# A change to a kernel

A Trainium2 kernel in Tile for eight cores. Each change is traced through the code before it is run; then its result is given, and at the end why.

## The inputs

From the reference program:

~~~python
D_MODEL = 1024
BATCH = 1
SEQ = 512
DEPTH = 2
N_BRANCH = 4
BRANCH_W = 256
SGU_GROUPS = 4
SGU_GD = BRANCH_W // SGU_GROUPS
SGU_CHUNK = 128
ATT_HEADS = 4
ATT_HD = 64
IDX_HEADS = 8
IDX_HD = 64
TOPK_MAX = 256
QBLOCK = 128
ROPE_THETA = 10000.0
MLSTM_HEADS = 4
MLSTM_HD = 64
MLSTM_CHUNK = 128
CONV_WIDTH = 3
D_FF = 4 * D_MODEL
EPS = 1e-6
SPLIT_SIZES = (
    BRANCH_W, BRANCH_W,
    ATT_HEADS * ATT_HD, ATT_HEADS * ATT_HD, ATT_HEADS * ATT_HD,
    IDX_HEADS * IDX_HD, IDX_HD, IDX_HEADS,
    MLSTM_HEADS * MLSTM_HD, MLSTM_HEADS * MLSTM_HD, MLSTM_HEADS * MLSTM_HD, MLSTM_HEADS * MLSTM_HD,
    MLSTM_HEADS, MLSTM_HEADS,
    BRANCH_W, BRANCH_W, BRANCH_W,
    N_BRANCH * D_MODEL,
)
IN_W = sum(SPLIT_SIZES)
kernel_name = "hybrid_gated_parallel_mixers"
_drawn_inputs = setup_float32
def setup_float32(seed: int = 0) -> dict:
    key = jax.random.key(0)
    ks = jax.random.split(key, 20)
    f32 = jnp.float32
    def nrm(k, shape, scale):
        return jax.random.normal(k, shape, f32) * scale
    def gain(k, shape):
        return 1.0 + 0.02 * jax.random.normal(k, shape, f32)
    f_bias = jnp.linspace(3.0, 6.0, MLSTM_HEADS, dtype=f32)[None, :] + 0.1 * jax.random.normal(ks[11], (DEPTH, MLSTM_HEADS), f32)
    return {
        "x": nrm(ks[0], (BATCH, SEQ, D_MODEL), 1.0),
        "ln_mix": gain(ks[1], (DEPTH, D_MODEL)),
        "w_in": nrm(ks[2], (DEPTH, D_MODEL, IN_W), D_MODEL ** -0.5),
        "sgu_norm": gain(ks[3], (DEPTH, BRANCH_W)),
        "sgu_w": nrm(ks[4], (DEPTH, SGU_GROUPS, SGU_CHUNK, SGU_CHUNK), SGU_CHUNK ** -0.5),
        "sgu_b": gain(ks[5], (DEPTH, SGU_GROUPS, SGU_CHUNK)),
        "q_norm": gain(ks[6], (DEPTH, ATT_HD)),
        "k_norm": gain(ks[7], (DEPTH, ATT_HD)),
        "kidx_norm": gain(ks[8], (DEPTH, IDX_HD)),
        "mlstm_i_bias": nrm(ks[10], (DEPTH, MLSTM_HEADS), 0.1),
        "mlstm_f_bias": f_bias,
        "mlstm_norm": gain(ks[12], (DEPTH, MLSTM_HEADS * MLSTM_HD)),
        "conv_w": nrm(ks[13], (DEPTH, CONV_WIDTH, BRANCH_W), CONV_WIDTH ** -0.5),
        "w_branch": nrm(ks[14], (DEPTH, N_BRANCH, BRANCH_W, D_MODEL), BRANCH_W ** -0.5),
        "w_out": nrm(ks[15], (DEPTH, D_MODEL, D_MODEL), D_MODEL ** -0.5),
        "ln_mlp": gain(ks[16], (DEPTH, D_MODEL)),
        "w_up": nrm(ks[17], (DEPTH, D_MODEL, D_FF), D_MODEL ** -0.5),
        "w_down": nrm(ks[18], (DEPTH, D_FF, D_MODEL), D_FF ** -0.5),
    }
def setup_float32(seed=0):
    import zlib
    import numpy as np
    out = dict(_drawn_inputs(seed))
    spreads = {}
    factors = {'sgu_norm': 8.0,
     'sgu_b': 6.31,
     'q_norm': 8.0,
     'k_norm': 8.0,
     'kidx_norm': 6.444,
     'mlstm_i_bias': 8.0,
     'mlstm_norm': 7.934}
    for name, (base, spread) in spreads.items():
        noise = np.random.default_rng([zlib.crc32(name.encode()), seed]).standard_normal(out[name].shape)
        drawn = base * np.exp(spread * noise) if base else spread * noise
        out[name] = __import__('jax').numpy.asarray(drawn.astype(out[name].dtype))
    for name, factor in factors.items():
        out[name] = (out[name] * factor).astype(out[name].dtype)
    return out
def setup_inputs():
    return {k: jnp.asarray(v).astype(jnp.bfloat16) for k, v in setup_float32(0).items()}
~~~

## The kernel

This version passes the check below. Parts that the changes do not touch are left out, as marked.

~~~python
import numpy as np
import concourse.bass as bass
from concourse import mybir
NC8 = 8
F16 = mybir.dt.float16
BF = mybir.dt.bfloat16
F32 = mybir.dt.float32
I16 = mybir.dt.int16
ACT = mybir.ActivationFunctionType
ALU = mybir.AluOpType
AX = mybir.AxisListType
ALL8 = ("core_a", "core_b", "hbm")
GROUPS = [list(range(8))]
EPS = 1e-6
NEG = -1e30
REPL = -3e38
NBR = 3664
CW = NBR // 8
O_AU, O_AV, O_BQ, O_BK, O_BV, O_QI, O_KI, O_WI = 0, 256, 512, 768, 1024, 1280, 1792, 1856
O_CQ, O_CK, O_CV, O_CO, O_CI, O_CF, O_DB, O_DC, O_DX = 1864, 2120, 2376, 2632, 2888, 2892, 2896, 3152, 3408
def input_shard_spec():
    return {
        "ln_mlp": (None, ALL8),
        "w_branch": (None, None, None, ALL8),
        "w_out": (None, None, ALL8),
        "w_up": (None, None, ALL8),
        "w_down": (None, ALL8, None),
        "sgu_w": (None, None, "hbm", None),
        "sgu_b": (None, None, "hbm"),
    }
def _tables():
# ... lines 32 to 43 left out
    for c in range(8):
# ... lines 45 to 56 left out
        f32[c, :, 306:370] = np.tile(cT, (4, 1))
        f32[c, :, 370:434] = np.tile(np.concatenate([-sT, sT], 0), (2, 1))
        sel = np.zeros((128, 4, 128), np.float32)
        for tt in range(4):
# ... lines 61 to 65 left out
        f16[c, :, 128:256] = np.tile(np.eye(64), (2, 2))
# ... lines 67 to 69 left out
        f16[c, :, 512:576] = np.tile(np.eye(64), (2, 1))
# ... lines 71 to 76 left out
        f16[c, 0:64, 704:832] = np.tile(np.eye(64), (1, 2))
# ... lines 78 to 84 left out
        bias[c, 0:64, 256:512] = np.tile(mb, (1, 4))
        e2 = np.tile(np.eye(64), (1, 2))
# ... lines 87 to 89 left out
def kernel(tc, ins, outs):
    nc = tc.nc
    V, S, G, PE = nc.vector, nc.scalar, nc.gpsimd, nc.tensor
# ... lines 93 to 98 left out
    with contextlib.ExitStack() as st:
        cp = st.enter_context(tc.sbuf_pool(name="const", bufs=1))
        wp = st.enter_context(tc.sbuf_pool(name="wts", bufs=2))
        bp = st.enter_context(tc.sbuf_pool(name="big", bufs=1))
        sp = st.enter_context(tc.sbuf_pool(name="work", bufs=1))
        pb = st.enter_context(tc.psum_pool(name="pbig", bufs=4))
        ps = st.enter_context(tc.psum_pool(name="psml", bufs=4))
        def pbig(shape=(128, 512), dt=F32, name="pbt"):
            return pb.tile(list(shape), dt, name=name, tag="pb")
        def psml(shape, dt=F32, name="pst"):
            return ps.tile(list(shape), dt, name=name, tag="ps")
        pid = nc.sync.partition_id()
        pidv = nc.vector.partition_id()
        idb = cp.tile([128, 128], BF, name="idb")
        idbf = idb[:]
        xf = bp.tile([128, 4, 1024], BF, name="xf", tag="g8", bufs=2)
        lnr = cp.tile([8, 128], BF, name="lnr")
# ... lines 116 to 120 left out
        c32 = cp.tile([128, t32.shape[2]], F32, name="c32")
        c16 = cp.tile([128, t16.shape[2]], F16, name="c16")
        cbf = cp.tile([128, tbf.shape[2]], BF, name="cbf")
# ... lines 124 to 126 left out
        id16, fold16, swap16 = c16[:, 0:128], c16[:, 128:256], c16[:, 256:384]
# ... lines 128 to 135 left out
        onesbf = cp.tile([128, 1], BF, name="onesbf")
        V.memset(onesbf[:], 1.0)
        mhalf = cp.tile([128, 16], F32, name="mhalf")
        G.memset(mhalf[:], -0.5)
        ones128 = cp.tile([128, 128], F16, name="ones128")
        V.memset(ones128[:], 1.0)
        ones128 = ones128[:]
        oh = cp.tile([4, 4, 64], F32, name="oh")
        ones16 = cp.tile([1, 64], BF, name="ones16")
        V.memset(ones16[:], 1.0)
        LW = []
        def alloc_w():
            w = {}
            w["w1"] = wp.tile([128, 8, CW], BF, name="w1", bufs=1)
            w["wq"] = wp.tile([128, 8, 512], BF, name="wq", bufs=1)
            w["wk"] = wp.tile([128, 8, 72], BF, name="wk", bufs=1)
            w["wf"] = wp.tile([128, 8, 8], BF, name="wf")
            w["wg"] = wp.tile([128, 8, 4, 128], BF, name="wg", bufs=1)
            w["wb"] = wp.tile([128, 4, 2, 128], BF, name="wb", bufs=1)
            w["wo"] = wp.tile([128, 8, 128], BF, name="wo", bufs=1)
            w["wu"] = wp.tile([128, 8, 512], BF, name="wu", bufs=1)
            w["wd"] = wp.tile([128, 4, 1024], BF, name="wd", bufs=1)
            w["gx"] = wp.tile([128, 2], BF, name="gx")
            w["gk"] = wp.tile([128, 1], BF, name="gk")
            w["qkg"] = wp.tile([64, 2, 64], BF, name="qkg")
            w["sg"] = wp.tile([64, 256], BF, name="sg", bufs=1)
            w["mn"] = wp.tile([64, 256], BF, name="mn", bufs=1)
            w["cw"] = wp.tile([128, 2, 3], BF, name="cw")
            w["ifb"] = wp.tile([4, 2], BF, name="ifb")
            w["sw"] = wp.tile([64, 4, 128], BF, name="sw", bufs=1)
            w["sbb"] = wp.tile([1, 4, 64], BF, name="sbb")
            return w
        def dep(load, after):
            if after is not None:
                tc.add_manual_dep(load.ins, after.ins.name,
                                  mybir.DependencyInfo(mybir.DependencyClass.Sync, mybir.DependencyReason.DATA))
        def load_tiny(l, after):
            w = LW[l]
            q = nc.sync
            dep(q.dma_start(out=w["ifb"][:, 0:1], in_=ins["mlstm_i_bias"][l].rearrange("(p o) -> p o", o=1)), after)
            dep(q.dma_start(out=w["ifb"][:, 1:2], in_=ins["mlstm_f_bias"][l].rearrange("(p o) -> p o", o=1)), after)
            dep(q.dma_start(out=w["gx"][:, 0:1], in_=ins["ln_mix"][l, bass.ds(pid * 128, 128)].rearrange("(p o) -> p o", o=1)), after)
            dep(q.dma_start(out=w["gx"][:, 1:2], in_=ins["ln_mlp"][l].rearrange("(p o) -> p o", o=1)), after)
# ... lines 179 to 201 left out
        def load_big(l, names, after=None):
# ... lines 203 to 237 left out
            def __init__(self, dsts, sems=None):
                self.cm = tc.collective(replica_groups=GROUPS, shared_outs=dsts, sems=sems or len(dsts))
                self.cc = self.cm.__enter__()
                self.i = 0
            def send(self, dst, src, **kw):
                sem = self.cc.sems[self.i]
                self.i += 1
                inc = self.cc.remote_dma_broadcast_einops(dst, src, remote_sem=sem, **kw)
                self.cc.wait_inc(sem, inc, acquire=[dst])
                return self.cc.last_trigger
            def close(self):
                self.cm.__exit__(None, None, None)
        AG = dict(repeat="R p f -> S p R f")
        def prep0(l):
            w = LW[l]
            gk32 = wp.tile([128, 1], F32, name="gk32")
            G.tensor_scalar(out=gk32[:], in0=w["gk"][:], scalar1=0.125, scalar2=0.0, op0=ALU.mult, op1=ALU.add)
            w["gk32"] = gk32
        def prep0x(l):
            w = LW[l]
            gx32 = wp.tile([128, 3], F32, name="gx32")
            G.tensor_copy(out=gx32[:, 0:2], in_=w["gx"][:])
            G.tensor_scalar(out=gx32[:, 2:3], in0=w["gx"][:, 1:2], scalar1=0.5, scalar2=0.0, op0=ALU.mult, op1=ALU.add)
            w["gx32"] = gx32
            ifb = wp.tile([4, 2], F32, name="ifb32")
            G.tensor_copy(out=ifb[:], in_=w["ifb"][:])
            w["ifb32"] = ifb
        def prep(l):
            w = LW[l]
            wki = wp.tile([128, 8, 128], F16, name="wki", bufs=1)
            wm = wp.tile([128, 8], F32, name="wm", bufs=1)
# ... lines 269 to 276 left out
            wsm = wp.tile([128, 8, 16], BF, name="wsm")
# ... lines 278 to 280 left out
        def prepc(l):
            w = LW[l]
            gk32 = w["gk32"]
            csg = wp.tile([128, 512], F32, name="csg", bufs=1)
            S.activation(out=csg[:], in_=cs16, func=ACT.Copy, scale=gk32[:, 0:1])
            w["csg"] = csg
        def prep2(l):
            w = LW[l]
            cw32 = wp.tile([128, 2, 3], F32, name="cw32")
            G.tensor_copy(out=cw32[:], in_=w["cw"][:])
            w["cw32"] = cw32
            cq = wp.tile([64, 2, 64], F16, name="cq")
            sq = wp.tile([64, 2, 64], F16, name="sq")
# ... lines 294 to 299 left out
        def prepw(l):
            w = LW[l]
            cw32 = w["cw32"]
            cwd = wp.tile([128, 2, 3, 128], F16, name="cwd", bufs=1)
            for a_ in range(2):
                for k_ in range(3):
                    S.activation(out=cwd[:, a_, k_, :], in_=id16, func=ACT.Copy, scale=cw32[:, a_, k_:k_ + 1])
            w["cwd"] = cwd
        def prep2c(l):
            w = LW[l]
            sm = wp.tile([64, 4, 128], F16, name="sm", bufs=1)
            G.tensor_tensor(out=sm[:], in0=w["sw"][:], in1=sgmask.unsqueeze(1).broadcast_to([64, 4, 128]), op=ALU.mult)
            w["sm"] = sm
            mn = wp.tile([64, 256], F32, name="mnh", bufs=1)
            G.tensor_scalar(out=mn[:], in0=w["mn"][:], scalar1=0.5, scalar2=0.0, op0=ALU.mult, op1=ALU.add)
            w["mnh"] = mn
            sb = wp.tile([1, 4, 64], BF, name="sb")
            G.tensor_scalar(out=sb[:], in0=w["sbb"][:], scalar1=0.5, scalar2=0.0, op0=ALU.mult, op1=ALU.add)
            w["sb"] = sb
        def prep2b(l):
            w = LW[l]
            pT = psml([64, 4, 2, 64], F16)
            for g in range(4):
                for h in range(2):
                    PE.transpose(pT[:, g, h, :], w["sm"][:, g, 64 * h:64 * h + 64], id16[0:64, 0:64])
            wT = wp.tile([64, 2, 4, 64], F16, name="wT", bufs=1)
            wtm = wp.tile([64, 4, 64], F16, name="wtm", bufs=1)
            S.activation(out=wT[:, 0], in_=pT[:, :, 0, :], func=ACT.Copy, scale=c32[0:64, 304:305])
            S.activation(out=wtm[:], in_=pT[:, :, 0, :], func=ACT.Copy, scale=c32[0:64, 305:306])
            w["wT"] = wT
            return lambda: V.tensor_tensor(out=wT[:, 1], in0=pT[:, :, 1, :], in1=wtm[:], op=ALU.add)
        def perm(ap, tt):
            return ap[:, 128 * tt:128 * tt + 128]
        def warm(n, pj=None):
            if pj is None:
                pj = psml([128, 512])
            for _ in range(n):
                PE.matmul(pj[:], lhsT=idbf, rhs=cbf[:, 0:512], start=True, stop=True)
            return pj
        def new_x():
            return [bp.tile([128, 8, 256], F16, name="Xh%d" % h) for h in range(2)]
        def new_sta():
            return sp.tile([128, 8, 4], F32, name="sta", bufs=2)
        def new_h(dt, name, **kw):
            return [bp.tile([128, 256], dt, name=name + str(h), **kw) for h in range(2)]
        def send_x(blk, h, X, xg):
            blk.send(X[h][:], xg[h][:], **AG)
        def send_stats(blk, sta, xcur):
            pst = psml([128, 4])
            for h in range(2):
                xq = sp.tile([128, 256], BF, name="xq", bufs=2)
                S.activation(out=xq[:], in_=xcur[h][:], func=ACT.Square)
                for tt in range(2):
                    PE.matmul(pst[:, 2 * h + tt:2 * h + tt + 1], lhsT=perm(xq[:], tt), rhs=onesbf[:], start=True, stop=True)
            sts = sp.tile([128, 4], F32, name="sts", bufs=2)
            V.tensor_copy(out=sts[:], in_=pst[:])
            return blk.send(sta[:], sts[:], **AG)
        def stats(sta, ss=None):
            if ss is None:
                ss = sp.tile([128, 4], F32, name="ss", bufs=2)
                V.tensor_reduce(out=ss[:], in_=sta[:].rearrange("p r t -> p t r"), axis=AX.X, op=ALU.add)
            ms = sp.tile([128, 4], F32, name="ms", bufs=2)
            V.tensor_scalar(out=ms[:], in0=ss[:], scalar1=1.0 / 1024, scalar2=EPS, op0=ALU.mult, op1=ALU.add)
            rs = rsqrt(ms[:], [128, 4], "rs", bufs=2)
            return ms, rs
        def to16(a, shape, name):
            r = sp.tile(shape, F16, name=name, bufs=2)
            V.tensor_copy(out=r[:], in_=a)
            return r
        def mkdiag(vals, n=2):
            dg = sp.tile([128, n, 128], F16, name="dg", bufs=2)
            for tt in range(n):
                V.tensor_scalar(out=dg[:, tt, :], in0=id16, scalar1=vals[:, tt:tt + 1], scalar2=None, op0=ALU.mult)
            return dg
        def rowmm(pr, dg, n=2):
            for tt in range(n):
                PE.matmul(perm(pr, tt), lhsT=ones128, rhs=dg[:, tt, :], start=True, stop=True)
        def rsqrt(ms, shape, name, bufs=1, dt=F32):
            r = sp.tile(shape, dt, name=name, bufs=bufs)
            G.tensor_tensor(out=r[:], in0=ms, in1=mhalf[0:shape[0], 0:shape[1]], op=ALU.pow)
            return r
        ET = mybir.EngineType
        st.enter_context(tc.manual_schedule(engines={ET.PE, ET.DVE, ET.Activation, ET.Pool}))
        M1i = bp.tile([128, 150], I16, name="M1")
        M1 = M1i[:].bitcast(F16)
        R1i = bp.tile([128, 9, 150], I16, name="R1")
        R1 = R1i[:].bitcast(F16)
        R2 = bp.tile([64, 9, 256], F16, name="R2")
        G.memset(R1i[:, 0, :], 0)
        G.memset(R2[:, 0, :], 0.0)
        v1 = bp.tile([64, 4, 65], F16, name="v1")
        G.memset(v1[:], 1.0)
        qbd = bp.tile([128, 2, 2, 64], F16, name="qbd")
        aqbd = bp.tile([128, 2, 2, 64], F16, name="aqbd")
        iqbd = bp.tile([128, 4, 2, 64], F16, name="iqbd")
        cbd = bp.tile([128, 2, 2, 65], F16, name="cbd")
# ... lines 396 to 399 left out
        act0 = cp.tile([128, 1], F32, name="act0")
        S.activation(out=act0[:], in_=onesbf[:], func=ACT.Exp)
        X = new_x()
        ss4 = cp.tile([128, 4], F32, name="ss4")
        xj = bp.tile([128, 4, 512], BF, name="xj", tag="s4")
        def stat0(t):
            S.activation(out=xj[:, 0:2].rearrange("p a b -> p (a b)"), in_=xf[:, t, :], func=ACT.Square, accum_out=ss4[:, t:t + 1])
        pln = psml([128, 8], BF)
        PE.transpose(pln[:], lnr[:], idbf[0:8, 0:8])
        gx8 = cp.tile([128, 8], F32, name="gx8")
        V.tensor_copy(out=gx8[:], in_=pln[:])
# ... lines 411 to 427 left out
        xin = sp.tile([128, 4, 128], BF, name="xin", tag="qkr")
        def own_x():
            px = psml([128, 4, 128], BF)
            for t in range(4):
                PE.transpose(px[:, t, :], xin[:, t, :], idbf)
            for h in range(2):
                S.copy(out=xs[h][:], in_=px[:, 2 * h:2 * h + 2].rearrange("p t c -> p (t c)"))
        for l in range(2):
            w = LW[l]
            Q = bp.tile([64, NBR], F16, name="Q")
            Qr = Q[:].rearrange("p (r f) -> p r f", r=8)
            Vr = bp.tile([128, 4, 256], F16, name="Vr")
            kTa = bp.tile([128, 8, 128], F16, name="kTa")
            YA = bp.tile([128, 8, 384], F16, name="YA", tag="g8", bufs=2)
            YBA = bp.tile([128, 8, 128], F16, name="YBA")
            ba = Block([Qr, Vr[:], R1i[:, 1:9, :], kTa[:], R2[:, 1:9, :], YA[:], YBA[:]])
            rss = []
            def rs_t(tt):
                return rss[0][:, tt:tt + 1]
            Psend = bp.tile([128, 4, CW], F16, name="Psend", tag="s4")
            pps = {}
            def proj(tt, k0=0, k1=8):
                if k0 == 0:
                    pps[tt] = pbig()
                pp = pps[tt]
                for k in range(k0, k1):
                    PE.matmul(pp[:, 0:CW], lhsT=perm(X[tt // 2][:, k, :], tt % 2), rhs=w["w1"][:, k, :], start=(k == 0), stop=(k == 7))
            def pevac(tt):
                S.activation(out=Psend[:, tt, :], in_=pps[tt][:, 0:CW], func=ACT.Copy, scale=rs_t(tt))
            pki = [pbig([128, 256]), pbig([128, 256])]
            Xo = bp.tile([128, 8, 64], F16, name="Xo")
            sqk = [sp.tile([64, 256], BF, name="sqk%d" % h) for h in range(2)]
            kit = sp.tile([128, 512], F16, name="kit", tag="gth")
# ... lines 461 to 467 left out
            def keys():
                for h in range(2):
                    V.tensor_tensor(out=kit[:, 256 * h:256 * h + 256], in0=pki[h][:], in1=w["csg"][:, 256 * h:256 * h + 256], op=ALU.mult)
                    S.activation(out=sqk[h][:], in_=pki[h][0:64, :], func=ACT.Square)
# ... lines 472 to 475 left out
            vm = sp.tile([128, 4], F32, name="vm")
            V.tensor_scalar(out=vm[:], in0=ms[:], scalar1=EPS, scalar2=None, op0=ALU.mult)
            if l == 1:
                keys()
            else:
                V.tensor_copy(out=xin[:], in_=xf[:, :, bass.ds(pidv * 128, 128)])
            rs16 = to16(rs4[:], [128, 4], "rs16")
            pown = psml([64, 16])
            for k in range(8):
# ... lines 485 to 489 left out
            qiF = sp.tile([128, 4, 64], F16, name="qiF")
            S.copy(out=qiF[:], in_=pqi[:])
            prs = psml([128, 1])
            for tt in range(4):
                PE.matmul(prs[:], lhsT=sel16[:, tt, :], rhs=rs16[:, tt:tt + 1], start=(tt == 0), stop=(tt == 3))
            pv = psml([128, 4])
            for tt in range(4):
                PE.matmul(pv[:, tt:tt + 1], lhsT=perm(sqk[tt // 2][:], tt % 2), rhs=onesbf[0:64], start=True, stop=True)
            pkd = pbig()
            PE.matmul(pkd[:], lhsT=fold16, rhs=kit[:], start=True, stop=True)
            if l == 1:
                proj(0, 4, 6)
            rsq = sp.tile([128, 1], F32, name="rsq")
            V.tensor_copy(out=rsq[:], in_=prs[:])
            own = sp.tile([64, 16], F32, name="own")
            V.tensor_scalar(out=own[:], in0=pown[:], scalar1=rsq[0:64, 0:1], scalar2=None, op0=ALU.mult)
            wi16 = sp.tile([64, 8], F16, name="wi16")
            V.tensor_copy(out=wi16[:], in_=own[:, 0:8])
            vk = sp.tile([128, 4], F32, name="vk")
# ... lines 509 to 512 left out
            dgk = sp.tile([128, 4, 128], F16, name="dgk", tag="scw")
            G.tensor_tensor(out=dgk[:], in0=id16.unsqueeze(1).broadcast_to([128, 4, 128]),
                            in1=rk[:].unsqueeze(2).broadcast_to([128, 4, 128]), op=ALU.mult)
            if l == 0:
                G.tensor_copy(out=oh[:], in_=id32[0:4, 0:4].unsqueeze(2).broadcast_to([4, 4, 64]))
            dgr = sp.tile([128, 4, 128], F16, name="dgr", tag="E_")
            G.tensor_tensor(out=dgr[:], in0=id16.unsqueeze(1).broadcast_to([128, 4, 128]),
                            in1=rs16[:].unsqueeze(2).broadcast_to([128, 4, 128]), op=ALU.mult)
            kid = sp.tile([128, 512], F16, name="kid", tag="ge")
            S.copy(out=kid[:], in_=pkd[:])
            psw = psml([128, 4, 64], name="psw")
            PE.matmul(psw[:].rearrange("p j t -> p (j t)"), lhsT=swap16, rhs=qiF[:].rearrange("p j t -> p (j t)"), start=True, stop=True)
            pw = psml([128, 8])
            pif = psml([4, 2, 64])
            PE.transpose(pif[:, 1, :], own[:, 12:16], id32[0:64, 0:64])
            PE.transpose(pif[:, 0, :], own[:, 8:12], id32[0:64, 0:64])
            PE.matmul(pw[:], lhsT=dup16, rhs=wi16[:], start=True, stop=True)
            qa = sp.tile([128, 4, 64], F32, name="qa", tag="ra")
            qb = sp.tile([128, 4, 64], F32, name="qb", tag="rb")
            V.tensor_tensor(out=qa[:], in0=pqi[:], in1=cosT.unsqueeze(1).broadcast_to([128, 4, 64]), op=ALU.mult)
            fr = sp.tile([4, 64], F32, name="fr")
            V.tensor_scalar(out=fr[:], in0=pif[:, 1, :], scalar1=w["ifb32"][:, 1:2], scalar2=None, op0=ALU.add)
            V.tensor_tensor(out=qb[:], in0=psw[:], in1=sinT.unsqueeze(1).broadcast_to([128, 4, 64]), op=ALU.mult)
            na = sp.tile([4, 64], F32, name="na")
            V.scalar_tensor_tensor(out=na[:], in0=fr[:], scalar=-1.0, in1=fr[:], op0=ALU.mult, op1=ALU.min)
# ... lines 538 to 544 left out
            wcol = sp.tile([128, 4], F16, name="wcol")
# ... lines 546 to 548 left out
            wsel = sp.tile([128, 4, 64], F16, name="wsel")
            V.tensor_tensor(out=wsel[:], in0=row16.unsqueeze(1).broadcast_to([128, 4, 64]),
                            in1=wcol[:].unsqueeze(2).broadcast_to([128, 4, 64]), op=ALU.mult)
            ir = sp.tile([4, 64], F32, name="ir")
            V.tensor_scalar(out=ir[:], in0=pif[:, 0, :], scalar1=w["ifb32"][:, 0:1], scalar2=None, op0=ALU.add)
            H = bp.tile([128, 8, 512], F16, name="H", tag="g8", bufs=2)
            Rb = bp.tile([128, 512], F16, name="Rb")
            def hmul(i, eng=V):
                h, k0 = i // 2, 4 * (i % 2)
                eng.tensor_tensor(out=H[:, k0:k0 + 4, 256 * h:256 * h + 256], in0=X[h][:, k0:k0 + 4, :],
                                  in1=Rb[:, 256 * h:256 * h + 256].unsqueeze(1).broadcast_to([128, 4, 256]), op=ALU.mult)
            rls = []
            for j in range(4):
                pi = pbig() if j < 1 else psml([128, 512])
                PE.matmul(pi[:], lhsT=iqbd[:, j].rearrange("p h t -> p (h t)"), rhs=kid[:], start=True, stop=True)
                rl = sp.tile([128, 512], F16, name="rl", tag="rl", bufs=4)
                if j % 2 == 1:
                    S.activation(out=rl[:], in_=pi[:], func=ACT.Relu, scale=rsq[:, 0:1])
                else:
                    V.tensor_scalar(out=rl[:], in0=pi[:], scalar1=0.0, scalar2=rsq[:, 0:1], op0=ALU.max, op1=ALU.mult)
                rls.append(rl)
            prk = psml([128, 256])
            for tt in range(4):
                PE.matmul(prk[64 * (tt // 2):64 * (tt // 2) + 64, 128 * (tt % 2):128 * (tt % 2) + 128], lhsT=ones128[:, 0:64], rhs=dgk[:, tt, :], start=True, stop=True)
            RK = sp.tile([128, 256], F32, name="RK")
            S.copy(out=RK[:], in_=prk[:])
            ea = sp.tile([4, 64], F32, name="ea")
            S.activation(out=ea[:], in_=na[:], func=ACT.Exp)
            la = sp.tile([4, 64], F32, name="la")
            S.activation(out=la[:], in_=ea[:], func=ACT.Ln, bias=1.0)
            dmy = sp.tile([4, 1], F32, name="dmy")
# ... lines 580 to 584 left out
            sc = sp.tile([128, 256], F32, name="sc")
            V.tensor_tensor(out=sc[:], in0=psc2[:], in1=RK[:], op=ALU.mult)
            V.tensor_tensor(out=sc[:], in0=sc[:], in1=cbias, op=ALU.add)
            prb = psml([128, 512])
            for tt in range(4):
                PE.matmul(perm(prb[:], tt), lhsT=ones128, rhs=dgr[:, tt, :], start=True, stop=True)
            S.copy(out=Rb[:], in_=prb[:])
            hmul(2, G)
            hmul(3, G)
            if l == 0:
                prep2c(0)
            if l == 0:
                proj(0)
                pevac(0)
                proj(1)
            else:
                proj(1, 3, 8)
            pevac(1)
# ... lines 603 to 605 left out
            TG = bp.tile([128, 4, 512], F16, name="TG")
            pgs = {}
            def gate(i):
                pg = pbig()
                pgs[i] = pg
                for k in range(8):
                    PE.matmul(pg[:], lhsT=w["wg"][:, k, i, :], rhs=H[:, k, :], start=(k == 0), stop=(k == 7))
            def gact(i):
                S.activation(out=TG[:, i, :], in_=pgs[i][:], func=ACT.Tanh, scale=0.5)
            scw = sp.tile([128, 256], F32, name="scw", tag="scw")
            m8 = sp.tile([128, 128], F32, name="m8")
            def topk_steps():
                for r in range(16):
                    cur = sc if r == 0 else scw
                    V.max(out=m8[:, 8 * r:8 * r + 8], in_=cur[:])
                    yield
                    if r < 15:
                        V.match_replace(out=scw[:], in_to_replace=m8[:, 8 * r:8 * r + 8], in_values=cur[:], imm_value=REPL)
                        yield
            tk = topk_steps()
            def T(n=1):
                for _ in range(n):
                    next(tk, None)
            T()
            T(3)
            lf = sp.tile([4, 64], F32, name="lf")
            V.scalar_tensor_tensor(out=lf[:], in0=fr[:], scalar=0.0, in1=la[:], op0=ALU.min, op1=ALU.subtract)
            T()
            bb = sp.tile([4, 64], F32, name="bb")
            V.tensor_tensor_scan(out=bb[:], data0=ones32[0:4, 0:64], data1=lf[:], initial=0.0, op0=ALU.mult, op1=ALU.add)
            T()
            gl = sp.tile([4, 64], F32, name="gl")
            V.tensor_tensor(out=gl[:], in0=ir[:], in1=bb[:], op=ALU.subtract)
            T()
            cm = sp.tile([4, 64], F32, name="cm")
            V.tensor_tensor_scan(out=cm[:], data0=ones32[0:4, 0:64], data1=gl[:], initial=-1e38, op0=ALU.mult, op1=ALU.max)
            T()
            nmc = sp.tile([4, 1], F32, name="nmc")
            V.tensor_scalar(out=nmc[:], in0=cm[:, 63:64], scalar1=-1.0, scalar2=None, op0=ALU.mult)
            wk = sp.tile([4, 64], F32, name="wk")
            S.activation(out=wk[:], in_=gl[:], func=ACT.Exp, bias=nmc[:, 0:1])
            dd = sp.tile([4, 8], F32, name="dd")
            V.tensor_scalar(out=dd[:, 0:4], in0=id32[0:4, 0:4], scalar1=bb[:, 63:64], scalar2=None, op0=ALU.mult)
            V.tensor_scalar(out=dd[:, 4:8], in0=id32[0:4, 0:4], scalar1=cm[:, 63:64], scalar2=None, op0=ALU.mult)
            hmul(0)
            hmul(1)
# ... lines 652 to 654 left out
            wkt = sp.tile([64, 4], F16, name="wkt")
            V.tensor_copy(out=wkt[:], in_=pwk[:])
            psc = psml([128, 8])
            PE.matmul(psc[:], lhsT=ones32[0:4, :], rhs=dd[:], start=True, stop=True)
            if l == 0:
                own_x()
            gate(0)
            T()
            V.tensor_copy(out=M1i[:, 130:146].bitcast(F32), in_=psc[:])
# ... lines 664 to 667 left out
            ba.send(Vr[:], Q[:, O_BV:O_BV + 256], repeat="R (t j) c -> S (R j) t c", sizes=dict(t=4, j=16))
            S.copy(out=v1[:, :, 0:64], in_=Q[:, O_CV:O_CV + 256].rearrange("p (h d) -> p h d", h=4))
            qk2 = sp.tile([64, 512], F32, name="qk2", tag="t2k", bufs=3)
            S.activation(out=qk2[:], in_=Q[:, O_BQ:O_BQ + 512], func=ACT.Square)
            kw = sp.tile([64, 4, 64], F16, name="kw")
            V.tensor_tensor(out=kw[:], in0=Q[:, O_CK:O_CK + 256].rearrange("p (h d) -> p h d", h=4),
                            in1=wkt[:].unsqueeze(2).broadcast_to([64, 4, 64]), op=ALU.mult)
            pdT = psml([128, 6, 64], F16)
            for j in range(6):
                PE.transpose(pdT[:, j, :], Q[:, O_DB + 128 * j:O_DB + 128 * j + 128], id16[0:64, 0:64])
            pst = psml([128, 2, 2, 65])
            for j in range(2):
                PE.matmul(pst[:, j].rearrange("p a b -> p (a b)"), lhsT=kw[:, 2 * j:2 * j + 2, :].rearrange("p h d -> p (h d)"),
                          rhs=v1[:, 2 * j:2 * j + 2, :].rearrange("p h d -> p (h d)"), start=True, stop=True)
            qks = Q[:, O_BQ:O_BQ + 512].rearrange("p (a h d) -> p a h d", a=2, h=4)
            ra = sp.tile([64, 2, 4, 64], F16, name="ra", tag="ra")
            rb = sp.tile([64, 2, 4, 64], F16, name="rb", tag="rb")
            G.tensor_tensor(out=ra[:], in0=qks, in1=w["cqg"][:].unsqueeze(2).broadcast_to([64, 2, 4, 64]), op=ALU.mult)
            dT = sp.tile([128, 6, 64], F16, name="dT")
            S.copy(out=dT[:], in_=pdT[:])
            M1s = M1[:, 0:130].rearrange("p (a e) -> p a e", a=2)
            S.copy(out=M1s[0:64], in_=pst[0:64, :, 0, :])
            S.copy(out=M1s[64:128], in_=pst[64:128, :, 1, :])
            for h in range(2):
                G.tensor_tensor(out=rb[:, :, :, 32 * h:32 * h + 32], in0=qks[:, :, :, 32 - 32 * h:64 - 32 * h],
                                in1=w["sqg"][:, :, 32 * h:32 * h + 32].unsqueeze(2).broadcast_to([64, 2, 4, 32]), op=ALU.mult)
            G.tensor_tensor(out=ra[:], in0=ra[:], in1=rb[:], op=ALU.add)
            nst = sp.tile([64, 8], F32, name="nst")
            V.tensor_reduce(out=nst[:], in_=qk2[:].rearrange("p (h d) -> p h d", h=8), axis=AX.X, op=ALU.add)
            T()
            nms = sp.tile([64, 8], F32, name="nms")
            V.tensor_scalar(out=nms[:], in0=nst[:], scalar1=1.0 / 64, scalar2=EPS, op0=ALU.mult, op1=ALU.add)
            zT = sp.tile([128, 2, 66], F16, name="zT")
# ... lines 701 to 705 left out
            qkr = sp.tile([64, 8, 64], F16, name="qkr", tag="qkr")
# ... lines 707 to 714 left out
            gx2 = sp.tile([64, 512], F32, name="gx2", tag="t2k", bufs=3)
            c0 = 0.7978845608028654
            S.activation(out=gx2[:], in_=Q[:, 0:512], func=ACT.Square, scale=(0.044715 * c0) ** 0.5)
            cqT = sp.tile([128, 4, 64], F16, name="cqT")
# ... lines 719 to 722 left out
            to = sp.tile([64, 256], F32, name="to", tag="t1k", bufs=4)
            S.activation(out=to[:], in_=Q[:, O_CO:O_CO + 256], func=ACT.Tanh, scale=0.5)
            T()
            gin = sp.tile([64, 512], F32, name="gin", tag="t2k", bufs=3)
            V.scalar_tensor_tensor(out=gin[:], in0=gx2[:], scalar=c0, in1=Q[:, 0:512], op0=ALU.add, op1=ALU.mult)
            gth = sp.tile([64, 512], F16, name="gth", tag="gth")
# ... lines 729 to 731 left out
            ge = sp.tile([64, 512], F16, name="ge", tag="ge")
            V.scalar_tensor_tensor(out=ge[:, 256:512], in0=gth[:, 256:512], scalar=1.0, in1=Q[:, 256:512], op0=ALU.add, op1=ALU.mult)
            gvs = sp.tile([64, 256], F32, name="gvs", tag="t1k", bufs=4)
            G.tensor_tensor(out=gvs[:], in0=ge[:, 256:512], in1=w["sg"][:], op=ALU.mult)
            junk = sp.tile([64, 256], F32, name="junk", tag="t1k", bufs=4)
            vms = sp.tile([64, 2], F32, name="vms")
# ... lines 738 to 742 left out
            Mk = sp.tile([128, 128], F16, name="Mk")
# ... lines 744 to 756 left out
            be = sp.tile([128, 4, 8], F32, name="be")
            V.tensor_copy(out=be[:], in_=sc8[:, 0])
            T()
            bi = sp.tile([128, 32], F32, name="bi")
            V.tensor_tensor_scan(out=bi[:], data0=seg, data1=be[:].rearrange("p h r -> p (h r)"), initial=0.0, op0=ALU.mult, op1=ALU.add)
            T()
            bs = sp.tile([128, 4, 8], F32, name="bs")
            V.tensor_tensor(out=bs[:], in0=bi[:].rearrange("p (h r) -> p h r", h=4), in1=be[:], op=ALU.subtract)
            V.tensor_tensor(out=be[:], in0=be[:], in1=jflag.unsqueeze(1).broadcast_to([128, 4, 8]), op=ALU.mult)
            tj = sp.tile([128, 4, 8], F32, name="tj")
            V.tensor_tensor(out=tj[:], in0=sc8[:, 1], in1=bs[:], op=ALU.subtract)
            bsum = sp.tile([128, 4], F32, name="bsum")
# ... lines 769 to 772 left out
            M2 = sp.tile([64, 256], F16, name="M2")
# ... lines 774 to 776 left out
            gp = sp.tile([128, 4], F32, name="gp")
# ... lines 778 to 782 left out
            e2 = sp.tile([128, 8, 2], F32, name="e2")
# ... lines 784 to 788 left out
            so = sp.tile([64, 256], F32, name="so", tag="t1k", bufs=4)
            G.tensor_tensor(out=so[:], in0=to[:], in1=w["mnh"][:], op=ALU.mult)
            G.tensor_tensor(out=so[:], in0=so[:], in1=w["mnh"][:], op=ALU.add)
            mp = sp.tile([4, 4], F32, name="mp")
# ... lines 793 to 795 left out
            mp4 = sp.tile([4, 1], F32, name="mp4")
            T()
            V.tensor_reduce(out=mp4[:], in_=mp[:], axis=AX.X, op=ALU.add)
            G_ = sp.tile([4, 64], F32, name="G_")
            V.tensor_scalar(out=G_[:], in0=cm[:], scalar1=mp4[:, 0:1], scalar2=-1.0, op0=ALU.max, op1=ALU.mult)
            ct = sp.tile([128, 8, 2, 65], F16, name="ct")
# ... lines 802 to 806 left out
            wie = sp.tile([4, 2, 64], F32, name="wie")
            S.activation(out=wie[:, 0, :], in_=G_[:], func=ACT.Exp, bias=mp4[:, 0:1])
            T()
            mt = sp.tile([4, 64], F32, name="mt")
# ... lines 811 to 817 left out
            E_ = sp.tile([64, 256], F32, name="E_", tag="E_")
# ... lines 819 to 828 left out
            YS = bp.tile([128, 6, 64], F16, name="YS")
            prev = sp.tile([64, 256], F16, name="prev")
            V.tensor_copy(out=zT[:, :, 0:2].unsqueeze(1), in_=R1[:, bass.ds(pidv, 1), 146:150].rearrange("p o (a e) -> p o a e", a=2))
            At = sp.tile([64, 4, 64], F16, name="At")
# ... lines 833 to 839 left out
            gact(1)
            gact(2)
            gact(3)
            wt_add()
            T(2)
            wt = sp.tile([64, 2, 4], F32, name="wt")
            V.tensor_copy(out=wt[:], in_=pwi[:])
            tot = sp.tile([64, 4, 65], F32, name="tot")
            V.tensor_tensor(out=tot[:], in0=pin[:], in1=wt[:, 0, :].unsqueeze(2).broadcast_to([64, 4, 65]), op=ALU.mult)
            T()
            V.tensor_tensor(out=tot[:], in0=pia[:], in1=tot[:], op=ALU.add)
            T()
            V.tensor_copy(out=prev[:].unsqueeze(1), in_=R2[:, bass.ds(pidv, 1), :])
            pgu = psml([128, 2, 64], F16)
            for j in range(2):
                PE.transpose(pgu[:, j, :], ge[:, 128 * j:128 * j + 128], id16[0:64, 0:64])
            guT = sp.tile([128, 2, 64], F16, name="guT")
            S.copy(out=guT[:], in_=pgu[:])
            pzc = psml([128, 2, 64])
            for a in range(2):
# ... lines 860 to 862 left out
            for g in range(4):
                o = pm[64 * (g % 2):64 * (g % 2) + 64, g // 2, :]
                PE.matmul(o, lhsT=prev[:, 64 * g:64 * g + 64], rhs=w["wT"][:, 0, g, :], start=True, stop=False)
                PE.matmul(o, lhsT=M2[:, 64 * g:64 * g + 64], rhs=w["wT"][:, 1, g, :], start=False, stop=False)
                PE.matmul(o, lhsT=ones16[:], rhs=w["sb"][:, g, :], start=False, stop=True)
            den = sp.tile([64, 4], F32, name="den")
            V.scalar_tensor_tensor(out=den[:], in0=tot[:, :, 64], scalar=-1.0, in1=tot[:, :, 64], op0=ALU.mult, op1=ALU.max)
            T()
            V.tensor_tensor(out=den[:], in0=den[:], in1=wt[:, 1, :], op=ALU.max)
            rec = sp.tile([64, 4], F32, name="rec")
# ... lines 873 to 875 left out
            hc = sp.tile([64, 4, 64], F32, name="hc", tag="t1k", bufs=4)
            V.tensor_tensor(out=hc[:], in0=tot[:, :, 0:64], in1=rec[:].unsqueeze(2).broadcast_to([64, 4, 64]), op=ALU.mult)
            hq = sp.tile([64, 4, 64], F32, name="hq", tag="t1k", bufs=4)
            S.activation(out=hq[:], in_=hc[:], func=ACT.Square)
            hs = sp.tile([64, 4, 64], F32, name="hs", tag="t1k", bufs=4)
# ... lines 881 to 883 left out
            hm = sp.tile([64, 4], F32, name="hm")
# ... lines 885 to 890 left out
            kT = kTa[:].rearrange("p r (a t j) -> p a t r j", a=2, t=4)
            pls = [pbig(), pbig()]
            for j in range(2):
                PE.matmul(pls[j][:], lhsT=aqbd[:, j].rearrange("p a t -> p (a t)"), rhs=kT[:, j], start=True, stop=False)
            warm(4)
            mB = sp.tile([64, 128], F32, name="mB")
            V.tensor_copy(out=mB[:, 0:127], in_=m8[64:128, 0:127][:, ::-1])
            V.tensor_copy(out=mB[:, 127:128], in_=m8[64:128, 127:128])
            mm_ = sp.tile([64, 128], F32, name="mm_")
            V.tensor_tensor(out=mm_[:, 0:127], in0=m8[0:64, 0:127], in1=mB[:, 0:127], op=ALU.min)
            V.tensor_tensor(out=mm_[:, 127:128], in0=m8[0:64, 127:128], in1=mB[:, 127:128], op=ALU.max)
            thr = sp.tile([128, 1], F32, name="thr")
            thm = sp.tile([64, 1], F32, name="thm")
# ... lines 904 to 906 left out
            nb = sp.tile([128, 256], BF, name="nb")
            V.tensor_scalar(out=nb[:], in0=sc[:], scalar1=thr[:, 0:1], scalar2=NEG, op0=ALU.is_lt, op1=ALU.mult)
            yc = sp.tile([64, 256], F16, name="yc")
            V.tensor_tensor(out=yc[:].rearrange("p (h d) -> p h d", h=4), in0=hs[:], in1=hr[:].unsqueeze(2).broadcast_to([64, 4, 64]), op=ALU.mult)
            for s in range(2):
                PE.matmul(pls[0][:, 256 * s:256 * s + 256], lhsT=msel[:, s, :], rhs=nb[:], start=False, stop=(s == 1))
            pyc = psml([128, 2, 64], F16)
            for j in range(2):
                PE.transpose(pyc[:, j, :], yc[:, 128 * j:128 * j + 128], id16[0:64, 0:64])
            for s in range(2):
                PE.matmul(pls[1][:, 256 * s:256 * s + 256], lhsT=msel[:, s, :], rhs=nb[:], start=False, stop=(s == 1))
            warm(3)
            S.copy(out=YS[:, 2:4], in_=pyc[:])
            ba.send(YA[:], YS[:].rearrange("p a t -> p (a t)"), **AG)
            T(40)
            YB = sp.tile([128, 2, 64], F16, name="YB")
# ... lines 923 to 925 left out
            mm = bp.tile([128, 4, 512], F16, name="mm", tag="s4")
            pzs = {}
            def branch(i):
                pz4 = pbig()
                pzs[i] = pz4
                for k in range(2):
                    rhs = YBv[:, k] if i == 1 else YAv[:, {0: 0, 2: 2, 3: 4}[i] + k]
                    PE.matmul(pz4[:], lhsT=w["wb"][:, i, k, :], rhs=rhs, start=(k == 0), stop=(k == 1))
            def bgate(i, h):
                hsl = slice(256 * h, 256 * h + 256)
                V.scalar_tensor_tensor(out=mm[:, i, hsl], in0=TG[:, i, hsl], scalar=1.0, in1=pzs[i][:, hsl], op0=ALU.add, op1=ALU.mult)
            def bfin(h):
                pz4 = pbig([128, 256])
                for k in range(2):
                    PE.matmul(pz4[:], lhsT=w["wb"][:, 1, k, :], rhs=YBv[:, k, 2 * h:2 * h + 2], start=(k == 0), stop=(k == 1))
                hsl = slice(256 * h, 256 * h + 256)
                V.scalar_tensor_tensor(out=mm[:, 1, hsl], in0=TG[:, 1, hsl], scalar=1.0, in1=pz4[:], op0=ALU.add, op1=ALU.mult)
                V.tensor_tensor(out=Ms[h][:], in0=mm[:, 0, hsl], in1=mm[:, 1, hsl], op=ALU.add)
                return bm.send(MA[h][:], Ms[h][:], **AG)
            for j in range(2):
                mx = sp.tile([128, 1], F32, name="mx", bufs=2)
                V.tensor_reduce(out=mx[:], in_=pls[j][:], axis=AX.X, op=ALU.max)
                V.tensor_scalar(out=mx[:], in0=mx[:], scalar1=-0.125, scalar2=None, op0=ALU.mult)
                Pm = sp.tile([128, 512], F16, name="Pm", tag="rl", bufs=4)
                sm_ = sp.tile([128, 1], F32, name="sm_", bufs=2)
                S.activation(out=Pm[:], in_=pls[j][:], func=ACT.Exp, scale=0.125, bias=mx[:, 0:1], accum_out=sm_[:])
                Pms.append((Pm, sm_))
            dgns = []
            for j in range(2):
                Pm, sm_ = Pms[j]
                rcs = sp.tile([128, 1], F32, name="rcs", bufs=2)
                V.reciprocal(out=rcs[:], in_=sm_[:])
                dgn = sp.tile([128, 128], F16, name="dgn", bufs=2)
                V.tensor_scalar(out=dgn[:], in0=id16, scalar1=rcs[:, 0:1], scalar2=None, op0=ALU.mult)
                dgns.append(dgn)
            ppts = []
# ... lines 962 to 967 left out
            for j in range(2):
                ppt = ppts[j]
                PT = sp.tile([128, 4, 128], F16, name="PT", tag="rl", bufs=4)
# ... lines 971 to 973 left out
            for j in range(2):
                PT = PTs[j]
# ... lines 976 to 984 left out
            g4 = lambda n, dt: [bp.tile([128, 8, 256], dt, name=n + str(h), tag="g4", bufs=4) for h in range(2)]
            MA = g4("MA", F16)
            X2, sta2 = new_x(), new_sta()
            DR = g4("DR", BF)
# ... lines 989 to 1021 left out
            U = [bp.tile([128, 4, 256], BF, name="U%d" % h, tag="U", bufs=2) for h in range(2)]
# ... lines 1023 to 1025 left out
            def r2row(h):
                pr2 = psml([128, 256])
                rowmm(pr2[:], dg2[h])
                S.copy(out=R2b[h][:], in_=pr2[:])
            pus = []
            def relu2(i):
                h, f, pu = pus[i]
                ur = sp.tile([128, 256], F32, name="ur", bufs=2)
                V.scalar_tensor_tensor(out=ur[:], in0=pu[:], scalar=0.0, in1=R2b[h][:], op0=ALU.max, op1=ALU.mult)
                S.activation(out=U[h][:, f, :], in_=ur[:], func=ACT.Square)
# ... lines 1036 to 1049 left out
            DS = [bp.tile([128, 8, 256], BF, name="DS%d" % h, tag="g8", bufs=2) for h in range(2)]
            x1g = [bp.tile([128, 256], F32, name="x1g%d" % h, tag="xsg%d" % h) for h in range(2)]
# ... lines 1052 to 1069 left out
            if l == 0:
# ... lines 1071 to 1073 left out
                X = MA
                xg, xs = new_h(F16, "xg"), new_h(F32, "xs")
            else:
                OA = [MA[h][:].rearrange("p a b -> p (a b)").bitcast(BF).rearrange("p (t r c) -> p t r c", t=2, r=8) for h in range(2)]
# ... lines 1078 to 1082 left out
            for h in range(2):
# ... lines 1084 to 1100 left out
                else:
                    os_ = sp.tile([128, 2, 128], BF, name="os_", bufs=2)
# ... lines 1103 to 1117 left out
~~~

## The check

Each version is built for the chip and then run in the instruction-level simulator with its race detector on. The run must end, and the outputs must be finite and agree with the reference within bounds. A version can fail by a data race, a semaphore race, a deadlock, NaN or inf, wrong values, a read of memory that it has not written, or a refusal by the build. The simulator fills memory that was never written with NaN and refuses most reads of bytes that still belong to an earlier tile. Tile gives a tile its slot at its first write; tiles of one tag take their slots in the order in which the code first writes them, while other ready work may be reordered; a deadlock over slots is found when the kernel is built.

## Change 1, to the kernel above

~~~diff
--- before.py
+++ after.py
@@ -515,9 +515,8 @@
                             in1=rk[:].unsqueeze(2).broadcast_to([128, 4, 128]), op=ALU.mult)
             if l == 0:
                 G.tensor_copy(out=oh[:], in_=id32[0:4, 0:4].unsqueeze(2).broadcast_to([4, 4, 64]))
-            dgr = sp.tile([128, 4, 128], F16, name="dgr", tag="E_")
-            G.tensor_tensor(out=dgr[:], in0=id16.unsqueeze(1).broadcast_to([128, 4, 128]),
-                            in1=rs16[:].unsqueeze(2).broadcast_to([128, 4, 128]), op=ALU.mult)
+            hrs = sp.tile([128, 4], F32, name="hrs")
+            G.tensor_scalar(out=hrs[:], in0=rs4[:], scalar1=0.5, scalar2=0.0, op0=ALU.mult, op1=ALU.add)
             kid = sp.tile([128, 512], F16, name="kid", tag="ge")
             S.copy(out=kid[:], in_=pkd[:])
             psw = psml([128, 4, 64], name="psw")
@@ -551,12 +550,6 @@
                             in1=wcol[:].unsqueeze(2).broadcast_to([128, 4, 64]), op=ALU.mult)
             ir = sp.tile([4, 64], F32, name="ir")
             V.tensor_scalar(out=ir[:], in0=pif[:, 0, :], scalar1=w["ifb32"][:, 0:1], scalar2=None, op0=ALU.add)
-            H = bp.tile([128, 8, 512], F16, name="H", tag="g8", bufs=2)
-            Rb = bp.tile([128, 512], F16, name="Rb")
-            def hmul(i, eng=V):
-                h, k0 = i // 2, 4 * (i % 2)
-                eng.tensor_tensor(out=H[:, k0:k0 + 4, 256 * h:256 * h + 256], in0=X[h][:, k0:k0 + 4, :],
-                                  in1=Rb[:, 256 * h:256 * h + 256].unsqueeze(1).broadcast_to([128, 4, 256]), op=ALU.mult)
             rls = []
             for j in range(4):
                 pi = pbig() if j < 1 else psml([128, 512])
@@ -585,12 +578,6 @@
             sc = sp.tile([128, 256], F32, name="sc")
             V.tensor_tensor(out=sc[:], in0=psc2[:], in1=RK[:], op=ALU.mult)
             V.tensor_tensor(out=sc[:], in0=sc[:], in1=cbias, op=ALU.add)
-            prb = psml([128, 512])
-            for tt in range(4):
-                PE.matmul(perm(prb[:], tt), lhsT=ones128, rhs=dgr[:, tt, :], start=True, stop=True)
-            S.copy(out=Rb[:], in_=prb[:])
-            hmul(2, G)
-            hmul(3, G)
             if l == 0:
                 prep2c(0)
             if l == 0:
@@ -604,14 +591,22 @@
                 proj(tt)
                 pevac(tt)
             TG = bp.tile([128, 4, 512], F16, name="TG")
+            TGt = bp.tile([128, 4, 4, 128], F16, name="TGt", tag="g8", bufs=2)
             pgs = {}
-            def gate(i):
+            def gate(tt):
                 pg = pbig()
-                pgs[i] = pg
+                pgs[tt] = pg
                 for k in range(8):
-                    PE.matmul(pg[:], lhsT=w["wg"][:, k, i, :], rhs=H[:, k, :], start=(k == 0), stop=(k == 7))
-            def gact(i):
-                S.activation(out=TG[:, i, :], in_=pgs[i][:], func=ACT.Tanh, scale=0.5)
+                    PE.matmul(pg[:], lhsT=perm(X[tt // 2][:, k, :], tt % 2), rhs=w["wg"][:, k].rearrange("p i c -> p (i c)"), start=(k == 0), stop=(k == 7))
+            def gact(tt):
+                S.activation(out=TGt[:, tt].rearrange("p i c -> p (i c)"), in_=pgs[tt][:], func=ACT.Tanh, scale=hrs[:, tt:tt + 1])
+            pgT = {}
+            def gtr(tt):
+                pgT[tt] = (psml if tt < 2 else pbig)([128, 4, 128], F16)
+                for i in range(4):
+                    PE.transpose(pgT[tt][:, i, :], TGt[:, tt, i, :], id16)
+            def gev(tt):
+                S.copy(out=TG[:, :, 128 * tt:128 * tt + 128], in_=pgT[tt][:])
             scw = sp.tile([128, 256], F32, name="scw", tag="scw")
             m8 = sp.tile([128, 128], F32, name="m8")
             def topk_steps():
@@ -647,8 +642,6 @@
             dd = sp.tile([4, 8], F32, name="dd")
             V.tensor_scalar(out=dd[:, 0:4], in0=id32[0:4, 0:4], scalar1=bb[:, 63:64], scalar2=None, op0=ALU.mult)
             V.tensor_scalar(out=dd[:, 4:8], in0=id32[0:4, 0:4], scalar1=cm[:, 63:64], scalar2=None, op0=ALU.mult)
-            hmul(0)
-            hmul(1)
             T(3)
             pwk = psml([64, 4])
             PE.transpose(pwk[:], wk[:], id32[0:4, 0:4])
@@ -877,6 +870,9 @@
             V.tensor_tensor(out=hc[:], in0=tot[:, :, 0:64], in1=rec[:].unsqueeze(2).broadcast_to([64, 4, 64]), op=ALU.mult)
             hq = sp.tile([64, 4, 64], F32, name="hq", tag="t1k", bufs=4)
             S.activation(out=hq[:], in_=hc[:], func=ACT.Square)
+            for tt in range(4):
+                gtr(tt)
+                gev(tt)
             hs = sp.tile([64, 4, 64], F32, name="hs", tag="t1k", bufs=4)
             G.tensor_tensor(out=hs[:], in0=hc[:], in1=so[:].rearrange("p (h d) -> p h d", h=4), op=ALU.mult)
             V.tensor_tensor(out=YS[:, 4:6], in0=pzc[:], in1=dT[:, 0:2], op=ALU.mult)
~~~

### Trace

1. Hunks in order.
   - Hunk 1 removes `dgr` (tag `E_`, Pool) and adds `hrs` [128,4] F32, written by Pool from `rs4`.
   - Hunk 2 removes `H` (tag `g8`), `Rb` and `hmul`.
   - Hunk 3 removes `prb` (a psml tile, four matmuls, one ACT copy) and two Pool `hmul` calls.
   - Hunk 4 adds `TGt` [128,4,4,128] F16 in tag `g8`, rewrites `gate` and `gact` per token tile, and adds `gtr` (PE transposes into two psml and two pbig tiles) and `gev` (ACT copy into `TG`).
   - Hunk 5 removes two DVE `hmul` calls.
   - Hunk 6 issues `gtr`/`gev` four times after `hq`.

2. `hrs`. `G.tensor_scalar(out=hrs[:], in0=rs4[:], scalar1=0.5, scalar2=0.0, ...)` reads SBUF only. `rs4` is written earlier, since `to16(rs4[:], [128, 4], "rs16")` already reads it at shape [128,4]. `hrs` has one slot per name, and the layer-1 write follows the layer-0 `gact` reads by Tile's tracking. Its use as `scale=hrs[:, tt:tt + 1]` is a [128,1] fp32 pointer operand, which the Trainium skill's ScalarE page allows. Legal.

3. Is the gate arithmetic the same? Before, H = X·Rb, where column t of Rb holds rs for token t, and the output was [channel, token] with Tanh of 0.5·pg. Now the output partition is the token, so the factor rs is per partition. For tt=0 the stationary is `X[0][:, k, 0:128]`; for tt=1 `X[0][:, k, 128:256]`; for tt=3 `X[1][:, k, 128:256]`. `proj` uses the same slices and scales by `rs_t(tt)`, column tt of the statistics, so the token-to-partition layout agrees. The moving operand `w["wg"][:, k]` is [128,4,128], contiguous, 512 columns; the output is 512 fp32, which is 2048 bytes, one bank. k runs 0..7 with start at 0 and stop at 7, one group per bank. F16 stationary with BF moving is the pairing `proj` issues with `w1`. The value is tanh(0.5·rs·ΣX·wg), with rs now fp32 and no F16 rounding of H. Same quantity.

4. Does the transpose put it back correctly? `TGt[:, tt, i, :]` is [token 128, channel 128]. `PE.transpose(pgT[tt][:, i, :], ..., id16)` gives [channel, token] in F16, input and output dtype alike. Each run is 128 two-byte elements at byte offset 256·i, so pairs fill aligned words, as the Trainium skill's PSUM page requires for transposes of narrow elements. `gev` reads [128,4,128] and writes `TG[:, :, 128*tt:128*tt+128]`, also [128,4,128]. For tt=0..3 the columns 0..511 are all covered, for every i. `bgate` reads `TG[:, i, hsl]`, with its definition and calls after the `gev` loop, so no read precedes the write. Every byte is covered.

5. Who writes `TGt` before `gtr` reads it? `gact(1)`, `gact(2)`, `gact(3)` are printed before `wt_add()`; `gact(0)` is in a left-out line, as are `gate(1..3)`. The calls ran over indices 0..3 in the old code, since the old TG needed all four i planes, and those lines are unchanged. All therefore precede `hq` if `gact(0)` keeps its place next to the others; every printed order fits that. Cross-engine order from ACT to PE is generated by Tile from the tile access.

6. Tag `g8`, two slots of the maximum size. `xf` is 8192 bytes, `YA` 6144, `H` 8192, `TGt` 4·4·128·2 = 4096, each `DS` 4096. Layer 0: `xf` holds one slot, released after the `xin` copy; `YA` takes the other; `TGt` needs the slot of `xf`, whose last printed read is on DVE well before `gact`. `TGt` is released after `gtr(3)`. The two `DS` tiles come later and need `TGt` and `YA` gone; `YA` is read by `branch`, also later than `gtr(3)`. Layer 1: `YA` and `TGt` take the slots of the two `DS`, finished at the end of layer 0. Could YA's first write come after TGt's? `Block` is handed `YA` ahead of `gact`, as it was ahead of `hmul(2)` for H. No cycle appears.

7. Lifetime of X. Readers are now the gates on PE instead of `hmul`. `X2 = new_x()` shares names `Xh0`, `Xh1`, and in layer 1 `X = MA` shares tag `g4` with the new `MA`. Can those be written while a gate still reads? Gate 3 must precede `gact(3)`, which is printed before the `pls` matmuls, and `g4`/`new_x()` appear after attention. The slot is granted only after the gate's release, and nothing the gates wait on depends on X2 or the new MA. Ordered.

8. PSUM slots at the `gtr` loop, four per pool. Psml: `pzc` is still to be read by DVE into `YS[:, 4:6]`, and `pm` may also be live. `pgu` is drained by `S.copy(out=guT...)`, ahead of `hq` on ACT. The mLSTM accumulators are read on DVE before `hc`, if psml at all. So two slots can serve `gtr(0)` and `gtr(1)`. Were only one free, `gtr(1)` would wait for `gev(0)`, which is issued before `gev(1)` on ACT and needs only `gtr(0)`. Pbig: the four `pgs` are released by the four `gact`; `gtr(2)` and `gtr(3)` take two, and `pls` then two more. No wait points backward in program order.

9. Engine-order cycle? ACT at `gev(0)` waits for PE `gtr(0)`; PE waits for `pm` and `pzc` matmuls earlier in its queue, whose operands `guT`, `prev` and `M2` come from earlier ACT, DVE and Pool work. DVE `YS[:, 4:6]` does not wait on `gev`. The chain is acyclic.

10. Removed blocks. `dgr` shared `E_` with a 1024-byte `E_` that now simply no longer follows it. `rs16` still feeds `prs`, `ones128` still feeds `prk`. SBUF shrinks by `Rb` (1 KiB) against 16 bytes of `hrs`. A stale reference to `H` or `Rb` in an unprinted line cannot be checked, though the only printed user of H was the old `gate`.

11. Weighing. No step ends in a failure. The riskiest new access is the read of `TGt` by `gtr` in a reused `g8` slot, closed by the printed `gact` calls ahead of `wt_add()` and by the release order of `xf`, `YA` and `DS`. Remaining doubt lies in left-out PSUM allocations around `pm`. The forecast is a pass.

Verdict before the run: it passes the check (chance of passing: 87 in 100).

### Result

The version passed the check.

## Why change 1 passed

A near version deadlocked:

~~~text
concourse.bass_interp.DeadlockException: Deadlock detected!
Tile pst_909 (needed by I-910, InstMatmult from kernel.py::337) is waiting for a slot of tag 'ps' of pool 'psml' (bufs=4); all of that tag's slots are held by pst_885, pst_890, pst_895, pst_900.
If the tiles on a line above must be live at the same time, raise bufs= for their tag or give some of them another tag.
Core 0, ins I-911, InstMatmult from kernel.py::337 deadlocked waiting for instruction I-910, InstMatmult from kernel.py::337 to start in instruction I-911
Core 0, ins I-912, InstMatmult from kernel.py::337 deadlocked waiting for instruction I-911, InstMatmult from kernel.py::337 to start in instruction I-912
[cut]
~~~

From that version to this one:

~~~diff
--- before.py
+++ after.py
@@ -603,5 +603,5 @@
             pgT = {}
             def gtr(tt):
-                pgT[tt] = psml([128, 4, 128], F16)
+                pgT[tt] = (psml if tt < 2 else pbig)([128, 4, 128], F16)
                 for i in range(4):
                     PE.transpose(pgT[tt][:, i, :], TGt[:, tt, i, :], id16)
@@ -871,4 +871,7 @@
             hq = sp.tile([64, 4, 64], F32, name="hq", tag="t1k", bufs=4)
             S.activation(out=hq[:], in_=hc[:], func=ACT.Square)
+            for tt in range(4):
+                gtr(tt)
+                gev(tt)
             hs = sp.tile([64, 4, 64], F32, name="hs", tag="t1k", bufs=4)
             G.tensor_tensor(out=hs[:], in0=hc[:], in1=so[:].rearrange("p (h d) -> p h d", h=4), op=ALU.mult)
@@ -882,6 +885,4 @@
             T(2)
             T(40)
-            for tt in range(4):
-                gtr(tt)
             kT = kTa[:].rearrange("p r (a t j) -> p a t r j", a=2, t=4)
             pls = [pbig(), pbig()]
@@ -913,8 +914,4 @@
             warm(3)
             S.copy(out=YS[:, 2:4], in_=pyc[:])
-            gev(0)
-            gev(1)
-            gev(2)
-            gev(3)
             ba.send(YA[:], YS[:].rearrange("p a t -> p (a t)"), **AG)
             T(40)
~~~

The riskiest point is the four `gtr` tiles. Each occupies a PSUM slot until its `gev` on ACT, and tag `ps` has `bufs=4`. The passing loop calls `gtr(tt)` and then `gev(tt)`, so each tile's release is issued before the next tile is requested. `(psml if tt < 2 else pbig)` also limits the `ps` demand to two tiles while `pzc` is still unread.

The near version took all four from `psml` before `kT` and issued the `gev` calls after `S.copy(out=YS[:, 2:4], in_=pyc[:])`. The message lists four holders, `pst_885`, `pst_890`, `pst_895` and `pst_900`. Their numbers are five apart, which fits one tile plus four transposes. Line 337 of the kernel is the matmul inside `warm`. After `pst_900` and its four transposes the numbers 905 to 908 fit the two `pls` tiles and their two printed matmuls, so the waiter `pst_909`, first used by matmul `I-910`, is the `pj` of `warm(4)`. On PE that matmul precedes the `pyc` transposes. The ACT copy of `pyc` waits for those transposes and stands before `gev(0)`, the first of the four releases, so the cycle closes.

The rule is that a slot must be freed by work that does not sit behind the slot's own waiter. It comes from the code (`bufs=4` and `manual_schedule`) and from the message.

The gate result keeps its value because `gact` scales each token partition by `hrs`, and the transposes restore the channel layout that `bgate` reads.

On a chip. No chip run of this version is shown, and a pass in the simulator leaves that open.

The trace in hindsight. The forecast was right. Step 8 decided it: the slots held at the loop, and "`gev(0)`, which is issued before `gev(1)` on ACT and needs only `gtr(0)`". Step 9 adds the acyclic engine order. 

Step 6 rested on a guess in "`YA` takes the other": the send of `YA` is printed after `gact`, and `Block` is handed `YA[:]` before it; whether `Block` counts as its first write is not shown. Step 9 names `guT` as an operand of the `pm` and `pzc` matmuls, but no printed matmul reads it, and the printed `pm` matmuls take `prev`, `M2`, `ones16` and the weights; the acyclic order does not depend on it. Steps 5 and 8 rested on left-out lines for `gact(0)` and for `pm`. The pass settles that these slots cause no deadlock and that no unprinted line still needs `H` or `Rb`.

To carry over. When new PSUM tiles are drained on another engine under `manual_schedule`, check, for each later request that finds all of that tag's slots held, that a drain which frees one is issued before anything in its own engine queue that depends on that request. Count the slots held at that request against `bufs`.
